# A change to a kernel

A Trainium2 kernel in raw Bass. Each change is traced through the code before it is run; then its result is given, and at the end why.

## The inputs

From the reference program:

~~~python
D_MODEL = 1024
BATCH = 1
SEQ = 128
DEPTH = 2
DEC_BATCH = 1
DEC_SEQ = 512
PAST_LEN = 128
GRID_W = 64
ROPE_BASE = 10000.0
EPS = 1e-6
Q_BLOCK = 128
DA_HEADS = 4
DA_DH = 64
DA_OUT = DA_HEADS * 2 * DA_DH
MLA_HEADS = 8
MLA_Q_RANK = 256
MLA_KV_RANK = 128
MLA_NOPE = 64
MLA_ROPE = 32
MLA_V = 64
MLA_OUT = MLA_HEADS * MLA_V
SWA_HEADS = 8
SWA_KV_HEADS = 2
SWA_DH = 64
WINDOW = 128
W_BLOCK = 128
SWA_OUT = SWA_HEADS * SWA_DH
IN_SIZES = (DA_OUT, DA_OUT, DA_OUT, MLA_Q_RANK, MLA_KV_RANK, MLA_ROPE,
            SWA_HEADS * SWA_DH, SWA_KV_HEADS * SWA_DH, SWA_KV_HEADS * SWA_DH)
IN_COLS = 3 * DA_OUT + MLA_Q_RANK + MLA_KV_RANK + MLA_ROPE + SWA_HEADS * SWA_DH + 2 * SWA_KV_HEADS * SWA_DH
N_EXPERTS = 16
EXPERT_FF = 1024
CAPACITY_FACTOR = 2
kernel_name = 'hybrid_flow_prefix_diffmla_swa_ec'
~~~

The reference program's inputs, by name, type and shape:

~~~text
x_prompt: float32 [1, 128, 1024]
x_sample: float32 [1, 512, 1024]
cache_da_k: float32 [1, 2, 128, 4, 128]
cache_da_v: float32 [1, 2, 128, 4, 128]
cache_mla_ckv: float32 [1, 2, 128, 128]
cache_mla_krope: float32 [1, 2, 128, 32]
cache_swa_k: float32 [1, 2, 128, 2, 64]
cache_swa_v: float32 [1, 2, 128, 2, 64]
c: float32 [1, 1024]
c_ctx: float32 [1024]
w_ada: float32 [2, 1024, 6144]
b_ada: float32 [2, 6144]
norm1: float32 [2, 1024]
norm2: float32 [2, 1024]
w_in: float32 [2, 1024, 2720]
da_lq1: float32 [2, 64]
da_lk1: float32 [2, 64]
da_lq2: float32 [2, 64]
da_lk2: float32 [2, 64]
da_subln: float32 [2, 128]
mla_q_norm: float32 [2, 256]
mla_w_qb: float32 [2, 256, 768]
mla_kv_norm: float32 [2, 128]
mla_w_kvb: float32 [2, 128, 1024]
swa_sink: float32 [2, 8]
w_gate: float32 [2, 1024, 3072]
w_br_da: float32 [2, 512, 1024]
w_br_mla: float32 [2, 512, 1024]
w_br_swa: float32 [2, 512, 1024]
w_o: float32 [2, 1024, 1024]
w_router: float32 [2, 1024, 16]
w_ff1: float32 [2, 16, 1024, 1024]
w_ff3: float32 [2, 16, 1024, 1024]
w_ff2: float32 [2, 16, 1024, 1024]
final_norm: float32 [1024]
~~~

## The kernel

This version passes the check below. Parts that the changes do not touch are left out, as marked.

~~~python
import math
from contextlib import ExitStack
import numpy as np
import concourse.bass as bass
from concourse import mybir
FP32 = mybir.dt.float32
FP32R = mybir.dt.float32r
ALU = mybir.AluOpType
ACT = mybir.ActivationFunctionType
AX = mybir.AxisListType
P = 128
D = 1024
KT = D // P
DEPTH = 2
NLAT, NPR, NCTX = 512, 128, 128
T = NLAT + NPR
TT = T // P
PRT = TT - 1
LT = NLAT // P
KEYS = NLAT + NCTX + NPR
# ... lines 21 to 24 left out
DA_H, DH = 4, 64
# ... lines 26 to 29 left out
IN_COLS = 3 * BR + QR + KVR + MROPE + SW_H * DH + 2 * SW_KV * DH
MLA_AT = 3 * BR
SWQ_AT = MLA_AT + QR + KVR + MROPE
SWK_AT = SWQ_AT + SW_H * DH
SWV_AT = SWK_AT + SW_KV * DH
NE, FF = 16, 1024
CAP_L, CAP_P = 2 * NLAT // NE, 2 * NPR // NE
CAP = CAP_L + CAP_P
# ... lines 38 to 43 stand in the diff
def _layout(parts):
    at, out = 0, {}
    for name, width in parts:
        out[name] = (at, at + width)
        at += width
    return out, at
CONST, CONST_COLS = _layout([
    ("ident", P), ("swap", P), ("swap32", MROPE), ("ones", P), ("mask_before", P), ("mask_after", P),
    ("iota", CAP_L), ("cos64", NLAT), ("sin64", NLAT), ("cos32", NLAT), ("sin32", NLAT)])
ROWS, NROWS = _layout([
    ("b_ada", 48), ("norm1", KT), ("norm2", KT), ("q_norm", 2), ("kv_norm", 1), ("subln", 1),
    ("final", KT), ("c", KT), ("c_ctx", KT)])
def shape_constants():
# ... lines 57 to 85 left out
    lam = np.array([[0.8 - 0.6 * math.exp(-0.3 * l) for l in range(DEPTH)]]).T
    lam = np.concatenate([lam, 1.0 - lam], axis=1).astype(np.float32)
# ... lines 88 to 90 left out
    def block(kind, c0, width=512):
# ... lines 92 to 122 left out
def _turns(parts):
    at, out = 0, {}
    for name, n in parts:
        out[name] = at
        at += n
    return out, at
# ... lines 129 to 135 stand in the diff
    ("pairs", 0)])
MM["combine_p"] = _mm_dense + PAIRS * PAIR_MM
MM_LAYER = MM["combine_p"] + 1
# ... lines 139 to 149 stand in the diff
NORM1_AT = 7
MM["norm1"] = MM["ada"] + NORM1_AT
SW_Q = [MM["mla_in"] + n for n in (4, 6, 8, 9)]
MLA_NORM = [MM["mla_in"] + n for n in (5, 7)]
DA_K = [MM["da_k_rot"] + 2 * m + 1 for m in range(4)]
DA_ROT = [MM["da_k_rot"] + (2 * m if m < 4 else 4 + m) for m in range(8)]
SW_K, SW_V = MM["sw_kv_rot"] + 2, MM["sw_kv_rot"] + 5
SW_ROT = [MM["sw_kv_rot"] + n for n in (0, 1, 3, 4, 6)]
H_TILES, H_AT = [], {}
def _h_tiles(name, turns, chunks, cols):
    H_AT[name] = len(H_TILES)
    for t_, c_, (c0, width) in zip(turns, chunks, cols):
        H_TILES.append((t_, c_, c0, width))
_four = [(m * P, P) for m in range(4)]
_h_tiles("da_q", [MM["da_q"] + m for m in range(4)], [FIRST["in"] + 2] * 4, _four)
_h_tiles("da_k", DA_K, [FIRST["in"] + 4] * 4, _four)
# ... lines 166 to 198 left out
def t_order(n, per_tile, every):
    p, o, at = {}, {}, 0
    for s in range(n + 2):
        if 1 <= s <= n:
            p[s - 1] = at
            at += 1
        if every and s >= per_tile + 3 and (s - 3) % per_tile == 0:
            o[(s - 3) // per_tile - 1] = at
            at += 1
    for t in range(TT):
        if t not in o:
# ... lines 210 to 221 stand in the diff
}
def build(nc, a):
    ctx = ExitStack()
    with ctx:
        place = {}
# ... lines 227 to 237 left out
        ctx.enter_context(nc.sbuf_tensor("arena", [P, ARENA], FP32))
        place["end"] = 0
        def sem(name):
            return ctx.enter_context(nc.semaphore(name))
# ... lines 242 to 248 left out
        pt = sb("pt", [P, 2, T])
# ... lines 250 to 254 left out
        rstd = tmp_r = sb("rstd", [P, T])
        const = sb("const", [P, CONST_COLS])
        rows = sb("rows", [NROWS, P])
        cols = sb("cols", [P, NROWS])
# ... lines 259 to 265 left out
        lam = sb("lam", [P, 8])
        ctx_in = sb("ctx_in", [P, 352])
        new_out = sb("new_out", [P, 512])
        stat = sb("stat", [P, 64])
# ... lines 270 to 278 left out
        def view(at, *shape):
            n = int(np.prod(shape))
            assert at + n <= SCRATCH, (at, shape)
            v = scratch[:, at:at + n]
            if len(shape) == 1:
                return v
            if len(shape) == 2:
                return v.rearrange("p (a b) -> p a b", b=shape[1])
            return v.rearrange("p (a b c) -> p a b c", b=shape[1], c=shape[2])
        ident = c_("ident")
        ones = c_("ones")
        da_q, da_k = view(0, 4, T), view(2560, 4, KEYS)
# ... lines 291 to 297 stand in the diff
        ml_q = [view(5120 + i * T, T) for i in range(2)]
        ml_k = [view(6400 + i * KEYS, KEYS) for i in range(2)]
        ml_otok = view(7936, TT, 512)
        ml_p = [view(10496 + i * T, T) for i in range(2)]
        ml_o = view(2048, 4, T)
        sw_q, sw_kraw = view(12288, 4, T), view(2560, KEYS)
        sw_k = view(3328, 2, KEYS)
        sw_v = view(4864, KEY_TILES, SW_KV * DH)
        sw_o = view(5632, 2, 512)
        sw_vraw = view(6656, T)
        sw_p = [view(6656 + i * 512, 512) for i in range(2)]
# ... lines 309 to 334 left out
        mm = [ctx.enter_context(nc.psum_tensor(f"mm{i}", [P, 1024], FP32)) for i in range(2)]
        tp = ctx.enter_context(nc.psum_tensor("tp", [P, 1024], FP32))
        oo = [ctx.enter_context(nc.psum_tensor(f"oo{i}", [P, 512], FP32)) for i in range(2)]
        slot_in = [sem(f"slot{i}_in") for i in range(RING)]
        chunks_free = sem("chunks_free")
        mm_full = [sem(f"mm{i}_full") for i in range(2)]
        mm_empty = [sem(f"mm{i}_empty") for i in range(2)]
        t_full, t_empty = sem("t_full"), sem("t_empty")
        o_full = [sem(f"o{i}_full") for i in range(2)]
        o_empty = [sem(f"o{i}_empty") for i in range(2)]
        const_in, x_in = sem("const_in"), sem("x_in")
        small_in, ctx_kin, ctx_vin, sw_vin, wr_in = (sem("small_in"), sem("ctx_kin"), sem("ctx_vin"),
                                                     sem("sw_vin"), sem("wr_in"))
        small_free, layer_free = sem("small_free"), sem("layer_free")
        cols_ready, silu_e, silu_ready, mod_ready = (sem("cols_ready"), sem("silu_e"), sem("silu_ready"),
                                                     sem("mod_ready"))
        lam_e, lam_e_done = sem("lam_e"), sem("lam_e_done")
        sq_ready, sq_used, var_ready, r0_ready = sem("sq_ready"), sem("sq_used"), sem("var_ready"), sem("r0_ready")
        scaled, h_ready = sem("scaled"), sem("h_ready")
# ... lines 354 to 359 stand in the diff
        c_normed, kr_ready, mq_roped = sem("c_normed"), sem("kr_ready"), sem("mq_roped")
        sw_kready, sw_roped = sem("sw_kready"), sem("sw_roped")
        sink_in, sink_e = sem("sink_in"), sem("sink_e")
        x_ready, sum_ready = sem("x_ready"), sem("sum_ready")
        x_spilled, x_back = sem("x_spilled"), [sem(f"x_back{i}") for i in range(2)]
        h_hi_ready, h_lo_ready = sem("h_hi_ready"), sem("h_lo_ready")
        dw_hi_ready, dw_ready, dw_used = sem("dw_hi_ready"), sem("dw_ready"), sem("dw_used")
        lg_ready, lg_e, aff_ready, pos_ready = sem("lg_ready"), sem("lg_e"), sem("aff_ready"), sem("pos_ready")
        hotp_ready, hot_ready, hotw_ready = sem("hotp_ready"), sem("hot_ready"), sem("hotw_ready")
        xhi_ready, xe_ready = sem("xhi_ready"), sem("xe_ready")
        w_hi_ready, w_ready, w_used = sem("w_hi_ready"), sem("w_ready"), sem("w_used")
        silu_out, hid_ready, hid_hi_ready = sem("silu_out"), sem("hid_ready"), sem("hid_hi_ready")
        ye_stored, ye_back, ye_done = sem("ye_stored"), sem("ye_back"), sem("ye_done")
        ye_hi_ready, aff_slot_ready = sem("ye_hi_ready"), sem("aff_slot_ready")
        y_ready, y_sent = sem("y_ready"), sem("y_sent")
        pe_waited = sem("pe_waited")
# ... lines 376 to 384 left out
        def wait_mm_full(eng, l, j, e=None):
            eng.wait_ge(mm_full[j % 2], mm_count(l, j, e))
        def wait_mm_empty(eng, l, j, e=None):
            eng.wait_ge(mm_empty[j % 2], mm_count(l, j, e))
        def wait_mm_read(eng, l, j, e=None):
            eng.wait_ge(mm_empty[j % 2], mm_count(l, j, e) + 1)
        def wait_t_full(eng, l, j, e=None):
            eng.wait_ge(t_full, t_count(l, j, e))
        def wait_t_empty(eng, l, j, e=None):
            eng.wait_ge(t_empty, t_count(l, j, e))
        def wait_t_read(eng, l, j, e=None):
            eng.wait_ge(t_empty, t_count(l, j, e) + 1)
        def wait_o_full(eng, l, j, e=None):
            eng.wait_ge(o_full[j % 2], o_count(l, j, e))
        def wait_o_empty(eng, l, j, e=None):
            eng.wait_ge(o_empty[j % 2], o_count(l, j, e))
# ... lines 401 to 414 left out
        def _(sp):
            sp.dma_start(const[:, :], a["const"]).then_inc(const_in, 16)
            sp.dma_start(tok[:, 0:LT, :], a["x_sample"][0].rearrange("(t p) c -> p t c", p=P)).then_inc(x_in, 16)
            sp.dma_start(tok[:, PRT, :], a["x_prompt"][0]).then_inc(x_in, 16)
            def chunk_source(l, kind, k0, c0, width):
# ... lines 420 to 424 left out
                w = {"ada": "w_ada", "in": "w_in", "gate": "w_gate", "br_da": "w_br_da",
                     "br_mla": "w_br_mla", "br_swa": "w_br_swa", "o": "w_o"}[kind]
                return a[w][l, r0:r0 + HALF * P, c0:c0 + width].rearrange("(k p) c -> p k c", p=P)
            def chunk_target(kind, slot, width):
                if kind == "qb":
                    return ring[slot][:, :, :].rearrange("p k c -> p (k c)")[:, 0:2 * MH * MQ].rearrange(
                        "p (k c) -> p k c", k=2)
# ... lines 432 to 438 stand in the diff
                                       ("subln", "da_subln", 1)):
                    lo, hi = ROWS[name]
                    sp.dma_start(rows[lo:hi, :], a[key][l].rearrange("(r c) -> r c", c=P)).then_inc(small_in, 16)
                for name, src in (("final", a["final_norm"]), ("c", a["c"][0]), ("c_ctx", a["c_ctx"])):
                    lo, hi = ROWS[name]
                    sp.dma_start(rows[lo:hi, :], src.rearrange("(r c) -> r c", c=P)).then_inc(small_in, 16)
                for i, key in enumerate(("da_lq1", "da_lk1", "da_lq2", "da_lk2")):
                    sp.dma_start(bc[:, i * DH:(i + 1) * DH], a[key][l].partition_broadcast(P)).then_inc(small_in, 16)
                sp.dma_start(bc[:, 4 * DH:4 * DH + SW_H], a["swa_sink"][l].partition_broadcast(P)).then_inc(small_in, 16)
                sp.dma_start(bc[:, 4 * DH + SW_H:], a["lam"][l].partition_broadcast(P)).then_inc(small_in, 16)
                def load(i):
                    kind, k0, c0, width = CHUNKS[i]
                    sp.wait_ge(chunks_free, l * LAYER_CHUNKS + (i + 1))
                    if i == FIRST["in"] + 2:
                        sp.dma_start(a["x_spill"], x[:, :, :]).then_inc(x_spilled, 16)
# ... lines 454 to 457 left out
                sp.wait_ge(layer_free, l + 1)
                sp.dma_start(da_ctx, a["cache_da_k"][0, l].rearrange("t h d -> t (h d)")).then_inc(ctx_kin, 16)
                sp.dma_start(ctx_in[:, 0:KVR], a["cache_mla_ckv"][0, l]).then_inc(ctx_kin, 16)
                sp.dma_start(ctx_in[:, KVR + MNOPE:KVR + MQ], a["cache_mla_krope"][0, l]).then_inc(ctx_kin, 16)
                sp.dma_start(ctx_in[:, 224:352], a["cache_swa_k"][0, l].rearrange("t h d -> t (h d)")).then_inc(ctx_kin, 16)
                sp.dma_start(da_v[:, LT, :], a["cache_da_v"][0, l].rearrange("t h d -> t (h d)")).then_inc(ctx_vin, 16)
                sp.dma_start(wr[:, :, :], a["w_router"][l].rearrange("(k p) e -> p k e", p=P)).then_inc(wr_in, 16)
                for i in range(FIRST["in"], FIRST["qb"] + 2):
                    load(i)
                for i in range(FIRST["qb"] + 2, N_DENSE):
                    if i == N_DENSE - 1:
                        wait_mm_full(sp, l, MM["sw_out"] + 14)
                        for n, tiles in enumerate((slice(0, 2), slice(2, KT))):
                            sp.dma_start(x[:, tiles, :], a["x_spill"][:, tiles, :]).then_inc(x_back[n], 16)
                    if i == FIRST["br_swa"] - 4:
                        wait_mm_full(sp, l, MM["mla_out"] + 1)
# ... lines 474 to 476 left out
                with sp.Fori(0, PAIRS) as e:
# ... lines 478 to 480 left out
                    for half, blocks in ((0, hidden), (1, hidden), (0, out), (1, out)):
                        for w, c0 in blocks:
                            for k0 in (0, HALF):
                                sp.wait_ge(chunks_free, l * LAYER_CHUNKS + e * PAIR_CHUNKS + (i + 1))
# ... lines 485 to 488 left out
            sp.wait_ge(y_ready, 2)
            sp.dma_start(a["y_sample"][0].rearrange("(t p) c -> p t c", p=P), tok[:, 0:LT, :]).then_inc(y_sent, 16)
            sp.dma_start(a["y_prompt"][0], tok[:, PRT, :]).then_inc(y_sent, 16)
            sp.wait_ge(y_sent, 32)
            sp.wait_ge(new_sent, DEPTH * NEW_STORES * 16)
            sp.wait_ge(v_sent, DEPTH * 2 * 16)
        @block.gpsimd
        def _(pool):
            pool.sem_inc(chunks_free, RING)
            pool.sem_inc(small_free, 1)
# ... lines 499 to 505 stand in the diff
                for n in range(24):
                    pool.wait_ge(w_ready, ada_part(l, n * UNITS + UNITS - 1))
                    pool.sem_inc(chunks_free, 1)
                consumed(MM["da_v"] + TT - 1, 2)
                consumed(MM["da_q"] + 3, 2)
# ... lines 511 to 523 left out
                with pool.Fori(0, PAIRS) as e:
                    for n in range(PAIR_CHUNKS):
                        pool.wait_ge(w_ready, pair_part(l, e, n * UNITS + UNITS - 1))
                        pool.sem_inc(chunks_free, 1)
        @block.tensor
        def _(pe):
# ... lines 530 to 603 left out
            def attention(l, n, score, tiles, p_ready, probs, v_of, width, tr, t_p, o_base, after):
                for s in range(n + 2):
                    if s < n:
                        score(s)
                    if 1 <= s <= n:
# ... lines 609 to 614 left out
                        last.then_inc(t_full, 1)
                    if s >= 2:
# ... lines 617 to 623 left out
                        last.then_inc(o_full[o % 2], 1)
                    after(s)
            def turn_outputs(l, j, o_tok, ready, n):
                pe.wait_ge(ready, n)
                wait_t_empty(pe, l, j)
                for k in range(4):
                    last = pe.transpose(tp[:, k * P:(k + 1) * P], o_tok[:, k * P:(k + 1) * P], ident)
                last.then_inc(t_full, 1)
            def latent_keys(t):
                return [(0, 512, 0), (512, T, 512)] if t < LT else [(T, KEYS, 0)]
            def window(t):
                lo, hi = max(t - 1, 0), min(t + 1, LT - 1)
                return lo, hi
            def window_tiles(t):
                if t == PRT:
# ... lines 639 to 645 stand in the diff
                pe.wait_ge(silu_ready, l + 1)
                for b in range(12):
                    j = ada_turn(b)
                    wait_mm_empty(pe, l, j)
                    for c in range(ADA_JOB):
                        m = ADA_JOB * b + c
                        pe.wait_ge(w_ready, ada_part(l, m))
                        for kk in range(UK):
                            k = c * UK + kk
                            for i, (a_, b_) in enumerate(((c_hi, w_lo), (c_lo, w_hi), (c_hi, w_hi))):
                                last = pe.matmul(mm[j % 2][0:2, 0:512], a_[:, k, :], b_[m % SPLITS][:, kk, :],
                                                 start=(k == 0 and i == 0), stop=(k == KT - 1 and i == 2))
                        last.then_inc(mm_full[j % 2] if c == ADA_JOB - 1 else w_used, 1)
# ... lines 659 to 662 left out
                wait_t_empty(pe, l, TR["ada"])
                pe.sem_inc(pe_waited, 1)
                for m in range(48):
                    last = pe.transpose(tp[:, 2 * m:2 * m + 2], ada_row[0:2, m * P:(m + 1) * P], ident[0:2, 0:2])
                last.then_inc(t_full, 1)
                pe.wait_ge(ctx_kin, l * 64 + 64)
                wait_t_empty(pe, l, TR["da_ctx"])
                for m in range(4):
                    last = pe.transpose(tp[:, m * P:(m + 1) * P], da_ctx[:, m * P:(m + 1) * P], ident)
                last.then_inc(t_full, 1)
                c = FIRST["in"]
                wait_chunks(l, c, 2)
                values(l, c, MM["da_v"], 0, 512, lambda k: pe.wait_ge(h_ready, l * 2 * KT + (k + 1)))
                def da_rotate(m):
                    src = da_q[:, m, 0:NLAT] if m < 4 else da_k[:, m - 4, 0:NLAT]
                    j = DA_ROT[m]
                    wait_mm_read(pe, l, MM["da_q"] + m if m < 4 else DA_K[m - 4])
                    wait_mm_empty(pe, l, j)
                    pe.matmul(mm[j % 2][:, 0:NLAT], c_("swap"), src, start=True, stop=True).then_inc(mm_full[j % 2], 1)
                for q in range(4):
                    product_h(l, q, (lambda k: pe.wait_ge(h_lo_ready, l * KT + (k + 1))) if q == 0 else None)
                for m in range(4):
                    da_rotate(m)
                    product_h(l, H_AT["da_k"] + m)
                for m in range(4, 8):
                    da_rotate(m)
                wait_t_empty(pe, l, TR["da_new"])
                for m in range(4):
                    last = pe.transpose(tp[:, m * P:(m + 1) * P], da_k[:, m, T:KEYS], ident)
                last.then_inc(t_full, 1)
                pe.wait_ge(da_roped, l + 1)
                wait_t_read(pe, l, TR["da_ctx"])
# ... lines 695 to 732 stand in the diff
                    wait_t_read(pe, l, TR["da"] + DA_TO[PRT])
                branch_out(l, FIRST["br_da"] - 2, MM["da_out"], da_q, da_turned, H_AT["da_gate"])
                wait_t_empty(pe, l, TR["mla_ctx"])
                pe.transpose(tp[:, 0:P], ctx_in[:, 0:KVR], ident)
                pe.transpose(tp[0:MQ, P:2 * P], ctx_in[:, KVR:KVR + MQ], ident).then_inc(t_full, 1)
# ... lines 738 to 751 left out
                pe.sem_inc(pe_waited, 1)
                pe.matmul(mm[j % 2][MNOPE:MQ, 0:NLAT], c_("swap32", slice(MNOPE, MQ)), ml_k[0][MNOPE:MQ, 0:NLAT],
                          start=True, stop=True).then_inc(mm_full[j % 2], 1)
                pe.wait_ge(c_normed, l * 2 + 2)
                wait_t_read(pe, l, TR["mla_ctx"])
# ... lines 757 to 1038 left out
        def _(act):
            def copy(out, in_, scale=1.0):
                return act.activation(out, in_, ACT.Copy, scale=scale)
# ... lines 1042 to 1063 left out
            def hi_of_tile(l, q):
                _, chunk, c0, width = H_TILES[q]
# ... lines 1066 to 1075 left out
            def gates(l, turn, turned, q0):
                for m in range(KT):
# ... lines 1078 to 1083 left out
                    act.activation(tmp[m % 2][:, :], mm[j % 2][:, 0:T], ACT.Exp, scale=-1.0).then_inc(mm_empty[j % 2], 1)
                    if m == 0:
                        turned()
            def exps(l, i0, i, j, out, width, sum_at):
                act.wait_ge(nm_ready, l * NM_LAYER + (i0 + i + 1))
# ... lines 1089 to 1095 stand in the diff
                act.wait_ge(lam_e, l + 1)
                act.activation(lam[:, 2:4], lam[:, 0:2], ACT.Exp).then_inc(lam_e_done, 1)
                def hi_of_ada(b):
                    for m in range(ADA_JOB * b, ADA_JOB * (b + 1)):
                        p = m - SPLITS
# ... lines 1101 to 1111 left out
                for b in range(12):
# ... lines 1113 to 1121 left out
                    copy(ada_row[0:2, b * 512:(b + 1) * 512], mm[j % 2][0:2, 0:512]).then_inc(mm_empty[j % 2], 1)
                shifts(l, 0, 0)
                wait_t_full(act, l, TR["da_ctx"])
                copy(da_k[:, :, NLAT:T], tp[:, 0:512].rearrange("p (m t) -> p m t", m=4)).then_inc(t_empty, 1)
# ... lines 1126 to 1130 left out
                for t in range(TT):
                    j = MM["da_v"] + t
                    wait_mm_full(act, l, j)
                    copy(da_v[:, t if t < LT else PRT + 1, :], mm[j % 2][:, 0:512]).then_inc(mm_empty[j % 2], 1)
                for m in range(4):
# ... lines 1136 to 1142 stand in the diff
                        hi_of_tile(l, 4 + m + 1)
                    wait_mm_full(act, l, j)
                    copy(da_k[:, m, 0:NLAT], mm[j % 2][:, 0:NLAT])
                    copy(da_k[:, m, T:KEYS], mm[j % 2][:, NLAT:T]).then_inc(mm_empty[j % 2], 1)
                wait_mm_read(act, l, MM["da_v"] + TT - 1)
                act.dma_start(a["new_da_v"][0, l].rearrange("t h d -> t (h d)"), da_v[:, PRT + 1, :]).then_inc(v_sent, 16)
                wait_t_full(act, l, TR["da_new"])
                copy(new_out[:, :], tp[:, 0:512]).then_inc(t_empty, 1)
                wait_t_read(act, l, TR["da_new"])
                act.dma_start(a["new_da_k"][0, l].rearrange("t h d -> t (h d)"), new_out[:, :]).then_inc(new_sent, 16)
                def turn_probs(l, j, i, n):
                    wait_t_full(act, l, j)
                    copy(pt[:, i % 2, 0:n * P], tp[:, 0:n * P]).then_inc(t_empty, 1)
                def turn_out_da(t):
# ... lines 1157 to 1180 stand in the diff
                act.drain()
                act.activation(da_r0, da_r0, ACT.Exp, scale=-0.5).then_inc(rs_done, 1)
                gates(l, MM["da_out"], lambda: [turn_out_da(t) for t in range(TT)], H_AT["da_gate"])
                act.wait_ge(merged_ready, l * 3 + 1)
                act.wait_ge(v_sent, l * 32 + 16)
                wait_t_full(act, l, TR["mla_ctx"])
                copy(ckv[:, NLAT:T], tp[:, 0:P])
                copy(ml_k[0][MNOPE:MQ, NLAT:T], tp[MNOPE:MQ, P:2 * P]).then_inc(t_empty, 1)
                for m in range(2):
# ... lines 1190 to 1192 left out
                    copy(cq[:, m, :], mm[j % 2][:, 0:T]).then_inc(mm_empty[j % 2], 1)
# ... lines 1194 to 1197 left out
                copy(ckv[:, T:KEYS], mm[j % 2][:, NLAT:T]).then_inc(mm_empty[j % 2], 1)
# ... lines 1199 to 1202 left out
                copy(ml_k[0][MNOPE:MQ, T:KEYS], mm[j % 2][MNOPE:MQ, NLAT:T]).then_inc(mm_empty[j % 2], 1)
# ... lines 1204 to 1220 left out
                for t in range(KEY_TILES):
                    j = MM["mla_v"] + t
                    wait_mm_full(act, l, j)
                    copy(ml_v[:, t, :], mm[j % 2][:, 0:512]).then_inc(mm_empty[j % 2], 1)
                wait_t_full(act, l, TR["mla_new"])
                act.wait_ge(new_sent, l * NEW_STORES * 16 + 16)
                copy(new_out[:, 0:P + MROPE], tp[:, 0:P + MROPE]).then_inc(t_empty, 1)
                wait_t_read(act, l, TR["mla_new"])
                act.dma_start(a["new_mla_ckv"][0, l], new_out[:, 0:P]).then_inc(new_sent, 16)
                act.dma_start(a["new_mla_krope"][0, l], new_out[:, P:P + MROPE]).then_inc(new_sent, 16)
                def head_in(hd, piece):
                    j = mla_prep(hd, piece)
                    wait_mm_full(act, l, j)
                    if piece == 0:
                        copy(ml_q[hd % 2][0:MQ, :], mm[j % 2][0:MQ, 0:T], MQ ** -0.5).then_inc(mm_empty[j % 2], 1)
                    else:
                        copy(ml_k[hd % 2][0:MNOPE, :], mm[j % 2][0:MNOPE, 0:KEYS]).then_inc(mm_empty[j % 2], 1)
                head_in(0, 0)
                head_in(0, 1)
                for s in range(MLA_N + 2):
                    if s < MLA_N:
                        hd, t = divmod(s, TT)
                        if 1 <= t <= 2 and hd < MH - 1:
                            head_in(hd + 1, t - 1)
                        width = T if t < LT else P
# ... lines 1246 to 1252 stand in the diff
                        turn_probs(l, TR["mla"] + MLA_TP[s - 1], s - 1, 5 if (s - 1) % TT < LT else 1)
                def mla_turned():
                    for t in range(TT):
                        wait_t_full(act, l, TR["mla"] + MLA_TO[t])
                        copy(ml_o[:, :, t * P:(t + 1) * P],
                             tp[:, 0:512].rearrange("p (m t) -> p m t", m=4)).then_inc(t_empty, 1)
                wait_o_full(act, l, OO["mla"] + MLA_N - 1)
# ... lines 1260 to 1263 left out
                copy(sw_kraw[:, NLAT:T], tp[:, 0:P]).then_inc(t_empty, 1)
# ... lines 1265 to 1268 left out
                copy(sw_kraw[:, T:KEYS], mm[j % 2][:, NLAT:T]).then_inc(mm_empty[j % 2], 1)
                j = SW_V
                wait_mm_full(act, l, j)
                copy(sw_vraw, mm[j % 2][:, 0:T]).then_inc(mm_empty[j % 2], 1)
                wait_t_full(act, l, TR["sw_vt"])
                copy(sw_v[:, 0:LT, :], tp[:, 0:NLAT].rearrange("p (t c) -> p t c", c=P))
                copy(sw_v[:, PRT + 1, :], tp[:, NLAT:T]).then_inc(t_empty, 1)
                wait_t_read(act, l, TR["sw_vt"])
                act.dma_start(a["new_swa_v"][0, l].rearrange("t h d -> t (h d)"), sw_v[:, PRT + 1, :]).then_inc(v_sent, 16)
                wait_t_full(act, l, TR["sw_new"])
                act.wait_ge(new_sent, l * NEW_STORES * 16 + 48)
                copy(new_out[:, 0:P], tp[:, 0:P]).then_inc(t_empty, 1)
                wait_t_read(act, l, TR["sw_new"])
                act.dma_start(a["new_swa_k"][0, l].rearrange("t h d -> t (h d)"), new_out[:, 0:P]).then_inc(new_sent, 16)
                def win_tiles(t):
                    return 1 if t == PRT else min(t + 1, LT - 1) - max(t - 1, 0) + 2
                for s in range(SW_N + 2):
                    if s < SW_N:
                        t, hd = divmod(s, SW_H)
                        width = win_tiles(t) * P
# ... lines 1289 to 1295 stand in the diff
                            act.wait_ge(sink_in, l * TT + (t + 1))
                            act.activation(stat[:, 40:48], stat[:, 32:40], ACT.Exp).then_inc(sink_e, 1)
                    elif s % 2 == 0 and s <= SW_N:
                        turn_probs(l, TR["sw"] + SW_TP[s - 1], s - 1, win_tiles((s - 1) // SW_H))
                    for t in range(TT):
                        if s == SW_H * (t + 1) + 3:
                            wait_t_full(act, l, TR["sw"] + SW_TO[t])
                            copy(sw_q[:, :, t * P:(t + 1) * P],
                                 tp[:, 0:512].rearrange("p (m t) -> p m t", m=4)).then_inc(t_empty, 1)
                def sw_turned():
                    wait_t_full(act, l, TR["sw"] + SW_TO[PRT])
                    copy(sw_q[:, :, PRT * P:T], tp[:, 0:512].rearrange("p (m t) -> p m t", m=4)).then_inc(t_empty, 1)
                wait_o_full(act, l, OO["sw"] + SW_N - 1)
# ... lines 1309 to 1315 left out
                act.activation(aff[:, :, :], aff[:, :, :], ACT.Exp).then_inc(lg_e, 1)
                for t in range(TT):
                    wait_t_full(act, l, TR["h_tok"] + t)
                    copy(tok[:, t, :], tp[:, :]).then_inc(t_empty, 1)
# ... lines 1320 to 1423 left out
        def _(dve):
            def tt(out, in0, in1, op):
                return dve.tensor_tensor(out, in0, in1, op)
            def ts(out, in0, s1, op0, s2=None, op1=None):
                if op1 is None:
                    return dve.tensor_scalar(out, in0, s1, None, op0)
                return dve.tensor_scalar(out, in0, s1, s2, op0, op1)
            def stt(out, in0, s, in1, op0, op1):
                return dve.scalar_tensor_tensor(out=out, in0=in0, scalar=s, in1=in1, op0=op0, op1=op1)
# ... lines 1433 to 1465 left out
            def lo_of_tile(l, q):
                _, chunk, c0, width = H_TILES[q]
# ... lines 1468 to 1472 left out
            def merge(l, turn, first, q0):
                for m in range(KT):
# ... lines 1475 to 1491 left out
                    dve.sem_inc(mm_empty[j % 2], 1)
                dve.sem_inc(merged_ready, 1)
            def neg_max(l, j, width, at):
                wait_mm_full(dve, l, j)
                return dve.tensor_reduce(stat[:, at:at + 1], mm[j % 2][:, 0:width], AX.X, ALU.max, negate=True)
            def turn_probs(l, j, i, n):
                wait_t_full(dve, l, j)
                dve.tensor_copy(pt[:, i % 2, 0:n * P], tp[:, 0:n * P]).then_inc(t_empty, 1)
            for t in range(TT):
                dve.wait_ge(t_full, t + 1)
                dve.tensor_copy(x[:, :, t * P:(t + 1) * P],
                                tp[:, :].rearrange("p (k t) -> p k t", k=KT)).then_inc(t_empty, 1)
            dve.memset(ctx_in[:, :], 0.0)
# ... lines 1505 to 1511 stand in the diff
                dve.sem_inc(t_empty, 1)
                dve.sem_inc(cols_ready, 1)
                dve.wait_ge(silu_e, l + 1)
                ts(silu_t[:, :], silu_t[:, :], 1.0, ALU.add)
                dve.drain()
                dve.reciprocal(silu_t[:, :], silu_t[:, :])
                dve.drain()
                for g, name in enumerate(("c", "c_ctx")):
                    lo, hi = ROWS[name]
                    tt(silu_t[:, g * KT:(g + 1) * KT], silu_t[:, g * KT:(g + 1) * KT], cols[:, lo:hi], ALU.mult)
# ... lines 1522 to 1529 left out
                dve.tensor_reduce(lam[:, 0:2], bc[:, 0:4 * DH].rearrange("p (g d) -> p g d", g=2)[:, :, 0:DH],
                                  AX.X, ALU.add).then_inc(lam_e, 1)
# ... lines 1532 to 1547 left out
                wait_t_full(dve, l, TR["ada"])
                tt(mod[:, :, :], tp[:, 0:96].rearrange("p (m g) -> p m g", g=2),
                   cols[:, b0:b0 + 48].unsqueeze(2).to_broadcast([P, 48, 2]), ALU.add).then_inc(t_empty, 1)
# ... lines 1551 to 1560 left out
                wait_mm_full(dve, l, MM["da_v"] + TT - 1)
# ... lines 1562 to 1565 left out
                for q in range(1, 5):
                    lo_of_tile(l, q)
                for m in range(8):
                    dst = da_q[:, m, 0:NLAT] if m < 4 else da_k[:, m - 4, 0:NLAT]
                    last = rope(l, DA_ROT[m], dst, slice(0, P), c_("cos64"), c_("sin64"), tmp[m % 2])
# ... lines 1571 to 1601 stand in the diff
                dve.wait_ge(rs_done, l + 1)
                tt(da_ss, da_ss, da_r0, ALU.mult)
                dve.drain()
                tt(da_ss, da_ss, da_r0, ALU.mult)
                dve.drain()
# ... lines 1607 to 1612 stand in the diff
                    r_ = da_r0[:, t * DA_H:(t + 1) * DA_H]
                    tt(o_, o_, r_.unsqueeze(2).to_broadcast([P, DA_H, P]), ALU.mult).then_inc(o_ready, 1)
                merge(l, MM["da_out"], True, H_AT["da_gate"])
                for q in range(1, 6):
                    lo_of_tile(l, H_AT["mla_in"] + q)
                refine_rstd(l, MLA_NORM[0], 1, QR)
                for m in range(2):
                    last = stt(cq[:, m, :], cq[:, m, :], col("q_norm", m), rstd[:, :], ALU.mult, ALU.mult)
# ... lines 1621 to 1629 left out
                wait_t_read(dve, l, TR["mla_ctx"])
# ... lines 1631 to 1644 left out
                def mla_keep(i):
                    hd, t = divmod(i, TT)
                    o = OO["mla"] + i
                    s0 = 16 + i % 8
# ... lines 1649 to 1718 left out
                        turn_probs(l, TR["sw"] + SW_TP[s - 1], s - 1, win_tiles((s - 1) // SW_H))
# ... lines 1720 to 1791 left out
                lo, _ = CONST["iota"]
# ... lines 1793 to 1938 left out
def kernel(**inputs):
# ... lines 1940 to 1942 left out
    table, lam = shape_constants()
# ... lines 1944 to 1955 left out
~~~

## The check

Each version is built for the chip and then run in the instruction-level simulator with its race detector on. The run must end, and the outputs must be finite and agree with the reference within bounds. A version can fail by a data race, a semaphore race, a deadlock, NaN or inf, wrong values, a read of memory that it has not written, or a refusal by the build. The simulator fills memory that was never written with NaN and refuses most reads of bytes that still belong to an earlier tile. The race detector takes semaphore waits and drains, with what follows from them, as order. Queue order serves between TensorE's matmuls and transposes, except in the row-tile case below; on another engine it does not order a compute instruction's write after an earlier compute instruction's read, whatever the distance. It also counts as data races, when nothing orders them, two engines on one PSUM bank and 32-partition quadrant, reads included; two matmuls from different row tiles of one tiling mode into one bank and quadrant; and two Pool instructions in which different Q7 cores both read or both write the same 16 partitions, the cores being counted from each operand's start partition. A wait on an engine's compute instruction covers its earlier compute instructions. Most reads of SBUF or PSUM bytes last written under another tensor's name are refused, padding included.

## Change 1, to the kernel above

~~~diff
--- before.py
+++ after.py
@@ -38,6 +38,7 @@
 PAIRS = NE // 2
 SLOTS_P = NE * CAP_P
 NEG = -1.0e30
+BIG = 3.0e38
 RING = 6
 HALF = 4
 CHUNK = HALF * 512
@@ -129,7 +130,7 @@
 DA_N, SW_N, MLA_N = TT * DA_H, TT * SW_H, TT * MH
 PAIR_MM, PAIR_T, PAIR_O = 8, 4, 8
 MM, _mm_dense = _turns([
-    ("ada", 13), ("da_v", TT), ("da_q", 4), ("da_k_rot", 12), ("da_s", 2 * DA_N),
+    ("ada", 13), ("da_v", TT), ("da_q", 4), ("da_k_rot", 12), ("da_s", 2),
     ("da_out", 16), ("mla_in", 10), ("kr_rot", 1), ("mla_v", KEY_TILES),
     ("mla_heads", MLA_N + 3 * MH), ("mla_out", 16), ("sw_kv_rot", 7),
     ("sw_s", SW_N), ("sw_out", 16), ("o", 8), ("norm2", 1), ("router", 1), ("gather_p", 2),
@@ -139,11 +140,11 @@
 MM_USES = [(MM_LAYER + 1) // 2, MM_LAYER // 2]
 T_BEFORE = TT
 TR, _t_dense = _turns([
-    ("cols", 1), ("ada", 1), ("da_ctx", 1), ("da_new", 1), ("da", DA_N + TT), ("mla_ctx", 1), ("mla_new", 1),
+    ("cols", 1), ("ada", 1), ("da_ctx", 1), ("da_new", 1), ("da", 1 + TT), ("mla_ctx", 1), ("mla_new", 1),
     ("mla", MLA_N + TT), ("sw_ctx", 1), ("sw_vt", 1), ("sw_new", 1), ("sw", SW_N + TT), ("lg", 1), ("aff", 1), ("h_tok", TT),
     ("pos", 1), ("hot_p", 1), ("pairs", 0)])
 T_LAYER = _t_dense + PAIRS * PAIR_T
-OO, _o_dense = _turns([("da", DA_N), ("mla", MLA_N), ("sw", SW_N), ("pairs", 0)])
+OO, _o_dense = _turns([("da", 2), ("mla", MLA_N), ("sw", SW_N), ("pairs", 0)])
 O_LAYER = _o_dense + PAIRS * PAIR_O
 O_USES = [O_LAYER // 2, O_LAYER // 2]
 assert O_LAYER % 2 == 0 and _o_dense % 2 == 0
@@ -210,12 +211,12 @@
             o[t] = at
             at += 1
     return p, o
-DA_TP, DA_TO = t_order(DA_N, DA_H, False)
+DA_TO = [1 + t for t in range(TT)]
 SW_TP, SW_TO = t_order(SW_N, SW_H, True)
 MLA_TP, MLA_TO = t_order(MLA_N, MH, False)
 NEW_STORES = 4
 SMALL_LOADS = 15
-NM_LAYER = 2 * DA_N + MLA_N + SW_N
+NM_LAYER = MLA_N + SW_N
 PER_LAYER = {
     "sq_ready": 2 * KT + 3, "sq_used": 2 * (KT - 1) + 1, "var_ready": 4, "r0_ready": 4,
     "scaled": 2 * KT, "h_ready": 2 * KT,
@@ -291,7 +292,10 @@
         da_v = view(5632, KEY_TILES, 512)
         da_o = view(12288, TT, 512)
         da_ss, da_r0 = view(14848, DA_N), view(14880, DA_N)
-        da_p = [[view(9728 + (2 * i + m) * T, T) for m in range(2)] for i in range(2)]
+        da_p1 = [view(8704 + i * T, T) for i in range(3)]
+        da_p2 = [view(8704 + (3 + i) * T, T) for i in range(2)]
+        da_s1, da_nm, da_s2, da_c = view(14912, DA_N), view(14944, 2, 2), view(14952, 2), view(14960, 2)
+        da_zero = view(14968, 1)
         da_ctx = view(0, 512)
         cq, ckv = view(0, 2, T), view(1280, KEYS)
         ml_v = view(2048, KEY_TILES, 512)
@@ -354,6 +358,9 @@
         da_roped, da_kctx_sent, nm_ready, p_mixed = (sem("da_roped"), sem("da_ctx_done"), sem("nm_ready"),
                                                      sem("p_mixed"))
         new_ready, new_sent, v_sent = sem("new_ready"), sem("new_sent"), sem("v_sent")
+        da_scored, da_moved, da_exped = sem("da_scored"), sem("da_moved"), sem("da_exped")
+        da_turned_p, da_copied = sem("da_turned_p"), sem("da_copied")
+        da_valued, da_kept = sem("da_valued"), sem("da_kept")
         ss_ready, o_ready = sem("ss_ready"), sem("o_ready")
         rs_ln, rs_done = sem("rs_ln"), sem("rs_done")
         e_ready, merged_ready = sem("e_ready"), sem("merged_ready")
@@ -432,7 +439,7 @@
                 if kind == "kvb":
                     return ring[slot][:, :, :].rearrange("p k c -> p (k c)")[:, 0:MH * (MNOPE + MV)]
                 return ring[slot][:, :, 0:width]
-            with sp.Fori(0, DEPTH) as l:
+            for l in range(DEPTH):
                 sp.wait_ge(small_free, l + 1)
                 for name, key, per in (("b_ada", "b_ada", 48), ("norm1", "norm1", KT), ("norm2", "norm2", KT),
                                        ("q_norm", "mla_q_norm", 2), ("kv_norm", "mla_kv_norm", 1),
@@ -499,7 +506,7 @@
             for s in (*mm_empty, t_empty, *o_empty):
                 pool.sem_inc(s, 1)
             pool.sem_inc(ye_stored, 32)
-            with pool.Fori(0, DEPTH) as l:
+            for l in range(DEPTH):
                 def consumed(turn, n, e=None):
                     wait_mm_full(pool, l, turn, e)
                     pool.sem_inc(chunks_free, n)
@@ -639,7 +646,7 @@
                     return 1
                 lo, hi = window(t)
                 return hi - lo + 2
-            with pe.Fori(0, DEPTH) as l:
+            for l in range(DEPTH):
                 pe.wait_ge(small_in, l * SMALL_LOADS * 16 + SMALL_LOADS * 16)
                 wait_t_empty(pe, l, TR["cols"])
                 pe.transpose(tp[:, 0:NROWS], rows[:, :], ident[0:NROWS, 0:NROWS]).then_inc(t_full, 1)
@@ -695,38 +702,51 @@
                 pe.wait_ge(ctx_vin, l * 16 + 16)
                 wait_mm_read(pe, l, MM["da_v"] + TT - 1)
                 wait_mm_read(pe, l, MM["da_v"] + TT - 2)
-                def da_score(i, m):
+                for b in range(2):
+                    wait_mm_empty(pe, l, MM["da_s"] + b)
+                    wait_o_empty(pe, l, OO["da"] + b)
+                    pe.sem_inc(mm_full[b], 1)
+                    pe.sem_inc(o_full[b], 1)
+                wait_t_empty(pe, l, TR["da"])
+                pe.sem_inc(t_full, 1)
+                def da_tiles(i):
+                    return list(range(5)) if i // DA_H < LT else [PRT + 1]
+                def da_score(i):
                     t, hd = divmod(i, DA_H)
-                    j = MM["da_s"] + 2 * i + m
-                    r = slice(m * DH, (m + 1) * DH)
-                    wait_mm_empty(pe, l, j)
-                    for lo, hi, at in latent_keys(t):
-                        last = pe.matmul(mm[j % 2][:, at:at + hi - lo], da_q[r, hd, t * P:(t + 1) * P],
-                                         da_k[r, hd, lo:hi], start=True, stop=True)
-                    last.then_inc(mm_full[j % 2], 1)
-                for s in range(DA_N + 2):
-                    i = s - 2
+                    if i > 0:
+                        pe.wait_ge(da_moved, l * 2 * DA_N + 2 * i)
+                    parts = latent_keys(t)
+                    for lo, hi, at in parts:
+                        for m in range(2):
+                            r = slice(m * DH, (m + 1) * DH)
+                            last = pe.matmul(mm[m][:, at:at + hi - lo], da_q[r, hd, t * P:(t + 1) * P],
+                                             da_k[r, hd, lo:hi], start=True, stop=True)
+                            if (lo, hi, at) == parts[-1]:
+                                last.then_inc(da_scored, 1)
+                for s in range(DA_N + 3):
                     if s < DA_N:
-                        da_score(s, 0)
-                    if i >= 0:
-                        n_tiles = 5 if i // DA_H < LT else 1
+                        da_score(s)
+                    if 2 <= s < DA_N + 2:
+                        i = s - 2
                         pe.wait_ge(p_mixed, l * DA_N + (i + 1))
-                        wait_t_empty(pe, l, TR["da"] + DA_TP[i])
-                        for b in range(n_tiles):
-                            last = pe.transpose(tp[:, b * P:(b + 1) * P], da_p[i % 2][0][:, b * P:(b + 1) * P], ident)
-                        last.then_inc(t_full, 1)
-                    if s < DA_N:
-                        da_score(s, 1)
-                    if i >= 0:
+                        if i > 0:
+                            pe.wait_ge(da_copied, l * DA_N + i)
+                        for b in range(len(da_tiles(i))):
+                            last = pe.transpose(tp[:, b * P:(b + 1) * P], da_p1[i % 3][:, b * P:(b + 1) * P], ident)
+                        last.then_inc(da_turned_p, 1)
+                    if s >= 3:
+                        i = s - 3
                         t, hd = divmod(i, DA_H)
-                        o = OO["da"] + i
-                        wait_t_read(pe, l, TR["da"] + DA_TP[i])
-                        wait_o_empty(pe, l, o)
-                        for b in range(n_tiles):
-                            last = pe.matmul(oo[o % 2][:, 0:P], pt[:, i % 2, b * P:(b + 1) * P],
-                                             da_v[:, b if t < LT else PRT + 1, hd * P:(hd + 1) * P],
-                                             start=(b == 0), stop=(b == n_tiles - 1))
-                        last.then_inc(o_full[o % 2], 1)
+                        pe.wait_ge(da_copied, l * DA_N + i + 1)
+                        if i >= 2:
+                            pe.wait_ge(ss_ready, l * DA_N + i - 1)
+                            pe.wait_ge(da_kept, l * DA_N + i - 1)
+                        tiles = da_tiles(i)
+                        for b, tile in enumerate(tiles):
+                            last = pe.matmul(oo[i % 2][:, 0:P], pt[:, i % 2, b * P:(b + 1) * P],
+                                             da_v[:, tile, hd * P:(hd + 1) * P],
+                                             start=(b == 0), stop=(b == len(tiles) - 1))
+                        last.then_inc(da_valued, 1)
                 def da_turned():
                     for t in range(TT):
                         turn_outputs(l, TR["da"] + DA_TO[t], da_o[:, t, :], o_ready, l * 3 * TT + (t + 1))
@@ -1089,7 +1109,7 @@
                 wait_mm_full(act, l, j)
                 act.activation(out, mm[j % 2][:, 0:width], ACT.Exp, bias=stat[:, sum_at:sum_at + 1],
                                accum_out=stat[:, sum_at + 16:sum_at + 17])
-            with act.Fori(0, DEPTH) as l:
+            for l in range(DEPTH):
                 act.wait_ge(cols_ready, l + 1)
                 lo, hi = ROWS["c"][0], ROWS["c_ctx"][1]
                 act.activation(silu_t[:, :], cols[:, lo:hi], ACT.Exp, scale=-1.0).then_inc(silu_e, 1)
@@ -1136,7 +1156,7 @@
                     j = MM["da_q"] + m
                     hi_of_tile(l, m + 1)
                     wait_mm_full(act, l, j)
-                    copy(da_q[:, m, :], mm[j % 2][:, 0:T], DH ** -0.5).then_inc(mm_empty[j % 2], 1)
+                    copy(da_q[:, m, :], mm[j % 2][:, 0:T], -(DH ** -0.5)).then_inc(mm_empty[j % 2], 1)
                 for m in range(4):
                     j = DA_K[m]
                     if m < 3:
@@ -1157,24 +1177,33 @@
                     wait_t_full(act, l, TR["da"] + DA_TO[t])
                     copy(da_q[:, :, t * P:(t + 1) * P], tp[:, 0:512].rearrange("p (m t) -> p m t", m=4),
                          lam[:, 7:8]).then_inc(t_empty, 1)
-                def keep_squares(i):
-                    o = OO["da"] + i
-                    wait_o_full(act, l, o)
-                    act.activation(rstd[:, 0:P], oo[o % 2][:, 0:P], ACT.Square, accum_out=da_ss[:, i:i + 1])
+                def da_exps(i):
+                    width = T if i // DA_H < LT else P
+                    for m in range(2):
+                        act.wait_ge(da_moved, l * 2 * DA_N + (2 * i + m + 1))
+                        p_ = (da_p1[i % 3] if m == 0 else da_p2[i % 2])[:, 0:width]
+                        total = da_s1[:, i:i + 1] if m == 0 else da_s2[:, i % 2:i % 2 + 1]
+                        act.activation(p_, p_, ACT.Exp, bias=da_nm[:, i % 2, m:m + 1], scale=-1.0, accum_out=total)
+                        act.drain()
+                        act.sem_inc(da_exped, 1)
+                def da_copy(i):
+                    width = T if i // DA_H < LT else P
+                    act.wait_ge(da_turned_p, l * DA_N + i + 1)
+                    if i >= 2:
+                        act.wait_ge(da_valued, l * DA_N + i - 1)
+                    copy(pt[:, i % 2, 0:width], tp[:, 0:width]).then_inc(da_copied, 1)
+                def da_squares(i):
+                    act.wait_ge(da_valued, l * DA_N + i + 1)
+                    act.activation(rstd[:, 0:P], oo[i % 2][:, 0:P], ACT.Square, accum_out=da_ss[:, i:i + 1])
                     act.drain()
                     act.sem_inc(ss_ready, 1)
-                for s in range(DA_N + 3):
+                for s in range(DA_N + 4):
+                    if s >= 4:
+                        da_squares(s - 4)
+                    if s < DA_N:
+                        da_exps(s)
                     if 2 <= s < DA_N + 2:
-                        turn_probs(l, TR["da"] + DA_TP[s - 2], s - 2, 5 if (s - 2) // DA_H < LT else 1)
-                    if s >= 3:
-                        keep_squares(s - 3)
-                    if s < DA_N:
-                        width = T if s // DA_H < LT else P
-                        for m in range(2):
-                            j = MM["da_s"] + 2 * s + m
-                            exps(l, 0, 2 * s + m, j, da_p[s % 2][m][:, 0:width], width, 2 * (s % 4) + m)
-                            act.drain()
-                            act.sem_inc(mm_empty[j % 2], 1)
+                        da_copy(s - 2)
                 hi_of_tile(l, H_AT["da_gate"])
                 act.wait_ge(rs_ln, l + 1)
                 act.activation(da_r0, da_ss, ACT.Ln)
@@ -1246,7 +1275,7 @@
                         j = mla_s(s)
                         if 1 <= s and s % 2 == 0:
                             turn_probs(l, TR["mla"] + MLA_TP[s - 1], s - 1, 5 if (s - 1) % TT < LT else 1)
-                        exps(l, 2 * DA_N, s, j, ml_p[s % 2][:, 0:width], width, s % 8)
+                        exps(l, 0, s, j, ml_p[s % 2][:, 0:width], width, s % 8)
                         act.drain()
                         act.sem_inc(mm_empty[j % 2], 1)
                     elif s % 2 == 0 and s <= MLA_N:
@@ -1289,7 +1318,7 @@
                         j = MM["sw_s"] + s
                         if 1 <= s and s % 2 == 0:
                             turn_probs(l, TR["sw"] + SW_TP[s - 1], s - 1, win_tiles((s - 1) // SW_H))
-                        exps(l, 2 * DA_N + MLA_N, s, j, sw_p[s % 2][:, 0:width], width, hd)
+                        exps(l, MLA_N, s, j, sw_p[s % 2][:, 0:width], width, hd)
                         act.drain()
                         act.sem_inc(mm_empty[j % 2], 1)
                         if hd == SW_H - 1:
@@ -1505,7 +1534,7 @@
             dve.drain()
             dve.sem_inc(x_ready, 1)
             dve.sem_inc(layer_free, 1)
-            with dve.Fori(0, DEPTH) as l:
+            for l in range(DEPTH):
                 wait_t_full(dve, l, TR["cols"])
                 dve.tensor_copy(cols[:, :], tp[:, 0:NROWS])
                 dve.drain()
@@ -1571,31 +1600,54 @@
                     if m < 3:
                         lo_of_tile(l, H_AT["da_k"] + m + 1)
                 last.then_inc(da_roped, 1)
+                dve.memset(da_zero, 0.0)
+                dve.drain()
+                def da_move(i):
+                    width = T if i // DA_H < LT else P
+                    for m in range(2):
+                        dve.wait_ge(da_scored, l * 2 * DA_N + (2 * i + m + 1))
+                        if m == 0 and i >= 3:
+                            dve.wait_ge(da_turned_p, l * DA_N + i - 2)
+                        if m == 1 and i >= 2:
+                            dve.wait_ge(p_mixed, l * DA_N + i - 1)
+                        dve.tensor_tensor_reduce((da_p1[i % 3] if m == 0 else da_p2[i % 2])[:, 0:width],
+                                                 mm[m][:, 0:width], da_zero.to_broadcast([P, width]), 1.0, BIG,
+                                                 ALU.add, ALU.min, da_nm[:, i % 2, m:m + 1]).then_inc(da_moved, 1)
                 def mix(i):
                     width = T if i // DA_H < LT else P
-                    s0 = 16 + 2 * (i % 4)
-                    for m in range(2):
-                        wait_mm_read(dve, l, MM["da_s"] + 2 * i + m)
-                    dve.reciprocal(stat[:, s0:s0 + 2], stat[:, s0:s0 + 2])
+                    dve.wait_ge(da_exped, l * 2 * DA_N + 2 * (i + 1))
+                    c = slice(i % 2, i % 2 + 1)
+                    dve.reciprocal(da_c[:, c], da_s2[:, c])
                     dve.drain()
-                    p1, p2 = da_p[i % 2][0][:, 0:width], da_p[i % 2][1][:, 0:width]
-                    ts(p2, p2, stat[:, s0 + 1:s0 + 2], ALU.mult, lam[:, 5:6], ALU.mult)
+                    stt(da_c[:, c], da_c[:, c], lam[:, 5:6], da_s1[:, i:i + 1], ALU.mult, ALU.mult)
                     dve.drain()
-                    stt(p1, p1, stat[:, s0:s0 + 1], p2, ALU.mult, ALU.add).then_inc(p_mixed, 1)
+                    p1, p2 = da_p1[i % 3][:, 0:width], da_p2[i % 2][:, 0:width]
+                    stt(p1, p2, da_c[:, c], p1, ALU.mult, ALU.add).then_inc(p_mixed, 1)
                 def da_keep(i):
                     t, hd = divmod(i, DA_H)
-                    o = OO["da"] + i
-                    dve.wait_ge(ss_ready, l * DA_N + (i + 1))
-                    dve.tensor_copy(da_o[:, t, hd * P:(hd + 1) * P], oo[o % 2][:, 0:P]).then_inc(o_empty[o % 2], 1)
-                for s in range(DA_N + 3):
+                    dve.wait_ge(da_valued, l * DA_N + i + 1)
+                    dve.tensor_copy(da_o[:, t, hd * P:(hd + 1) * P], oo[i % 2][:, 0:P]).then_inc(da_kept, 1)
+                for s in range(DA_N + 4):
                     if s < DA_N:
-                        for m in range(2):
-                            neg_max(l, MM["da_s"] + 2 * s + m, T if s // DA_H < LT else P, 2 * (s % 4) + m)\
-                                .then_inc(nm_ready, 1)
+                        da_move(s)
+                    if s == DA_N:
+                        for b in range(2):
+                            dve.sem_inc(mm_empty[b], 1)
                     if 1 <= s <= DA_N:
                         mix(s - 1)
-                    if s >= 3:
-                        da_keep(s - 3)
+                    if s >= 4:
+                        da_keep(s - 4)
+                dve.wait_ge(da_copied, l * DA_N + DA_N)
+                dve.wait_ge(ss_ready, l * DA_N + DA_N)
+                dve.drain()
+                for b in range(2):
+                    dve.sem_inc(o_empty[b], 1)
+                dve.sem_inc(t_empty, 1)
+                dve.reciprocal(da_s1, da_s1)
+                dve.drain()
+                for _ in range(2):
+                    tt(da_ss, da_ss, da_s1, ALU.mult)
+                    dve.drain()
                 lo_of_tile(l, H_AT["da_gate"])
                 ts(da_ss, da_ss, 1.0 / P, ALU.mult, EPS, ALU.add).then_inc(rs_ln, 1)
                 dve.drain()
@@ -1607,6 +1659,8 @@
                 ts(da_ss, da_ss, -0.5, ALU.mult, 1.5, ALU.add)
                 dve.drain()
                 tt(da_r0, da_r0, da_ss, ALU.mult)
+                dve.drain()
+                tt(da_r0, da_r0, da_s1, ALU.mult)
                 dve.drain()
                 for t in range(TT):
                     o_ = da_o[:, t, :].rearrange("p (h d) -> p h d", h=DA_H)
~~~

### Trace

1. Hunks in order.
- Adds `BIG`.
- `MM["da_s"]` shrinks from 40 turns to 2, `TR["da"]` to 1+5, `OO["da"]` to 2.
- `DA_TO = [1..5]`; `NM_LAYER` loses the 40 DA counts.
- New views: `da_p1` (3), `da_p2` (2), `da_s1`, `da_nm`, `da_s2`, `da_c`, `da_zero`.
- Seven new semaphores.
- `Fori` becomes a Python loop on all five engines.
- PE: hand-off on `mm`, `oo`, `tp`; scores into `mm[m]`, transposes into `tp`, values into `oo[i % 2]`.
- ACT: `da_q` scale negated; `da_exps`, `da_copy`, `da_squares`; `nm_ready` offsets moved.
- DVE: `da_move` by `tensor_tensor_reduce`, new `mix`, `da_keep` now waits on `da_valued`, hand-back, rescaling by `da_s1`.

2. Constants. DA_N = 5·4 = 20, T = 640, KEYS = 768. MM loses 38 turns, an even number, so `j % 2` parity of later turns holds. OO dense is 2+40+40 = 82, even, so the assert holds. `NM_LAYER` = 80, and the ACT offsets 0 and `MLA_N` match, since DVE's DA increments of `nm_ready` are gone.

3. Views, in fp32 columns. `da_v` spans 5632 to 5632+6·512 = 8704. `da_p1` spans 8704 to 10624, `da_p2` 10624 to 11904, below `da_o` at 12288. `da_s1` 14912–14932, `da_nm` 14944–14948, `da_s2` 14952, `da_c` 14960, `da_zero` 14968–14969. None overlap; `da_r0` ends at 14900. `SCRATCH` is left out, so the bound on 14969 cannot be formed. Of the earlier users of 8704–9728, `ml_otok` of the layer before (7936 to 10496) is printed; others may be in left-out lines.

4. Hand-off. PE waits `wait_mm_empty(MM["da_s"] + b)`, `wait_o_empty(OO["da"] + b)`, `wait_t_empty(TR["da"])`, then raises each full semaphore once. DVE returns `mm_empty[b]` at s == 20, after `da_move(19)`, and `o_empty`, `t_empty` after `da_copied` and `ss_ready` reach 20 plus a drain. One full and one empty per turn: the counts agree. The `mm_empty` increments at s == 20 have no drain in front of them, so they follow only the dispatch of `da_move(19)`. Whether the next `mm` writer in `branch_out` has another wait is in left-out lines. This stays a possible fault, late in the DA phase.

5. Scores. `mm[0]` and `mm[1]` are separate tensors, so row tile 0 (partitions 0–63) and row tile 64 write different banks. `da_scored` rises on the last part for m=0, then m=1: values 2i+1, 2i+2. DVE waits `2 * i + m + 1`. For t<4 the m=0 increment sits on the (512, 640) matmul, which follows the (0, 512) one of the same row tile. PE rewrites `mm` for i only after `da_moved >= 2 * i`, both moves of i−1. i=1 waits 2, i=19 waits 38. This hazard is closed.

6. `da_move` operands. One PSUM tensor input, `da_zero` broadcast from SBUF, written by `dve.memset` and drained. Output SBUF, accumulator `da_nm`. Scores are negated, so min gives −max, and Exp(−p + nm) = exp(s − max). The language of `tensor_tensor_reduce`'s arguments is not printed; the Trainium skill does not say whether the form is refused.

7. Reuse of `da_p1[i % 3]`: move i waits `da_turned_p >= i - 2`, the transposes of i−3; i=3 waits 1. Reuse of `da_p2[i % 2]`: waits `p_mixed >= i - 1`, mix(i−2). `da_nm[i % 2]`: its reader exps(i−2) is covered because mix(i−2), earlier on DVE, waited `da_exped >= 2(i−1)`. `da_s2[i % 2]`: ACT writes it for i after `da_moved >= 2i+2`, which follows the wait on `p_mixed` for i−2. `da_c[i % 2]`: read by the last `stt` of mix(i−2), rewritten by mix(i); the `p_mixed` wait in move(i), m=1, orders these. All close on printed waits.

8. `tp` and `pt`. Transpose i waits `da_copied >= i`; `da_copy(i)` waits `da_turned_p >= i+1` and, for `pt[i % 2]`, `da_valued >= i - 1`. Value i waits `da_copied >= i+1`. Only one engine touches `tp` at a time.

9. Deadlock? PE s=3: score 3 needs moves of 2 (DVE s=2), transpose 1 needs mix(1) (DVE s=2) and copy 0 (ACT s=2), value 0 needs copy 0. ACT s=4 squares(0) needs value 0 (PE s=3). PE s=5 value 2 needs `ss_ready >= 1` and `da_kept >= 1` (ACT and DVE s=4). DVE s=4: move(4) needs score 4 and transpose 1, mix(3) needs exps(3), keep(0) needs value 0. Every wait points to an earlier or same trip with no cycle; the last trip, value 19 at s=22, needs 18 of each, met at s=21.

10. `oo` readers. Before: `da_keep` waited `ss_ready`, so DVE read `oo` after ACT's Square and drain. The removed wait goes with the old block. Now both readers wait only on the producer:
- ACT: `act.wait_ge(da_valued, l * DA_N + i + 1)`, then Square reading `oo[i % 2][:, 0:P]`.
- DVE: `dve.wait_ge(da_valued, l * DA_N + i + 1)`, then `tensor_copy` reading `oo[i % 2][:, 0:P]`.
`oo[0]` is [128, 512] fp32, one bank; both read all four quadrants. The Trainium skill, "PSUM — Partial Sum Buffer", states that a ScalarE read with a VectorE read on one bank and quadrant collides, and the check counts reads.

11. Does anything order squares(0) and keep(0) indirectly? Both sit at s=4. On ACT, squares(0) comes first, then exps(4), then copy(2). On DVE, s=4 runs move(4), mix(3), keep(0). mix(3) waits `da_exped >= 8`, raised by exps(3) at ACT s=3, before squares(0). move(4) waits `da_scored >= 10`; score 4 on PE waited only `da_moved >= 8`, and earlier PE waits reach `da_copied >= 1` (ACT s=2). `da_turned_p >= 2` is transpose 1, same origin. None covers squares(0). The reverse: squares(0) waits `da_valued >= 1`, value 0, which has no `da_kept` wait (i < 2); earlier ACT waits reach `da_moved >= 8`, before keep(0). Neither order exists. The same holds for every i: keep(i) at s=i+4 sees exps(i+3), while squares(i) precedes exps(i+4). ScalarE and VectorE read bank `oo[0]` unordered at i=0, layer 0.

12. Remaining. Math: p1 + p2·(λ·s1/s2) = s1·mixed, so the output is s1 times too large; `da_ss` times (1/s1)² and `da_r0` times 1/s1 undo it. `rstd[:, 0:P]` rewrites are separated by the drain. The ACT write of `da_s1` is covered by `da_exped`. The unrolled layer loop doubles the code; no printed limit applies.

13. Weighing. The unordered pair of PSUM reads in step 11 is present on every schedule and appears at the first head of layer 0, ahead of the possible hand-back fault of step 4. Only a build refusal of `tensor_tensor_reduce` or the scratch bound could come earlier, and no printed line shows either. The forecast is a data race on bank `oo[0]`.

Verdict before the run: it fails with a data race (chance of passing: 5 in 100).

### Result

The version failed with a data race.

~~~text
PsumBankConflict: PSUM bank conflict (core 0): DVE READ(oo0) and the earlier Activation READ(oo0) both use PSUM bank 6, partitions 0-31, and nothing orders them: the earlier instruction is Activation instruction #144 and engine DVE is only synchronized with Activation instructions through #142.
Prior Instruction I-13014 : ACT Activation wait:S[da_valued]>=1 out=[dt.float32@rstd_69_set:[[640, 128], [1, 128]], dt.float32@scratch_58_set+14848:[[15872, 128], [1, 1]]] in=[dt.float32@oo0_set:[[512, 128], [1, 128]], 0, 1, 0] func=ActivationFunctionType.Square 
Current Instruction I-17443 : DVE TensorCopy wait:S[da_valued]>=1 out=[dt.float32@scratch_58_set+12288:[[15872, 128], [1, 128]]] in=[dt.float32@oo0_set:[[512, 128], [1, 128]]]  update:S[da_kept]++1
~~~

## Trying a fix

Step 11 found this fault. The message's Square and TensorCopy, both with `wait:S[da_valued]>=1`, are squares(0) and keep(0) reading `oo0`, PSUM bank 6; DVE knows Activation only through #142, before Square #144. `da_keep` has to wait for the drained `ss_ready`.

~~~diff
--- before.py
+++ after.py
@@ -1626,5 +1626,5 @@
                 def da_keep(i):
                     t, hd = divmod(i, DA_H)
-                    dve.wait_ge(da_valued, l * DA_N + i + 1)
+                    dve.wait_ge(ss_ready, l * DA_N + i + 1)
                     dve.tensor_copy(da_o[:, t, hd * P:(hd + 1) * P], oo[i % 2][:, 0:P]).then_inc(da_kept, 1)
                 for s in range(DA_N + 4):
~~~

`ss_ready` reaches i+1 only after Square i has drained, and that Square waited for value i, so keep(i) follows both. Value i+2 still waits for `da_kept`. No cycle arises: squares(i) opens ACT trip i+4 and needs only value i, which needs keep(i-2). Counts stay the same. The `mm_empty` hand-back looks safe, since PE has waited for the last `p_mixed`; left-out lines and `tensor_tensor_reduce` values remain the risk. Chance of passing: 77 in 100.

The patched version passed the check.

The run confirms the cure: each copy now waits for the drained Square on its bank, and the check passes. Nothing was run on a chip. The patch gives up the freedom of `da_keep` to start before the Square, where a collision was possible. The waits on `ss_ready` in front of value i and at the DA hand-back are now implied by `da_kept` and by `da_keep(19)`, and stay in.

## Why change 1 failed

The rule is the check's: two engines on one PSUM bank and quadrant need an order, reads included. The Trainium skill, "PSUM — Partial Sum Buffer", agrees: a ScalarE read overlapping a VectorE read there raises a collision error, and the readers mostly get wrong data. A chip would be harmed whenever the two overlap. In the original passing kernel the wait on `ss_ready` protected this copy.

The trace in hindsight. Steps 10 and 11 decided it, and they hold.

Step 3 rested on the left-out `SCRATCH`. The message's `scratch` row of 15872 columns exceeds 14969, which closes that doubt. Step 6's doubt is settled too: the build accepted `tensor_tensor_reduce`, and the patched version's outputs passed.

Step 4 is false where it says that the `mm_empty` increments at s == 20 have no drain in front of them. At s == 19, `mix(18)` runs after `da_move(19)` and calls `dve.drain()` twice, so both moves have ended before the increments. The suspected hand-back fault does not exist, whatever the left-out lines of `branch_out` hold. The patched version leaves those increments alone.

To carry over. When a change moves a VectorE or ScalarE reader of a PSUM tile onto the producer's semaphore, check whether another engine reads the same bank and quadrant. If one does, one of the two reads must be ordered after the other has completed, by a direct wait or through a chain of other waits.
